# A change to a kernel

A Trainium2 kernel in Tile for eight cores. Each change is traced through the code before it is run; then its result is given, and at the end why.

## The inputs

From the reference program:

~~~python
D_MODEL = 1024
BATCH = 1
SEQ = 256
DEPTH = 1
MEM_LEN = 256
D_CONV = D_MODEL
CONV_KERNEL = 31
D_SHORT = D_MODEL
SHORT_KERNEL = 3
D_POOL = D_MODEL
POOL_WINDOWS = (2, 4, 8, 16)
N_POOL_GROUPS = 4
POOL_GROUP = D_POOL // N_POOL_GROUPS
N_BRANCHES = 3
D_IN_PROJ = 2 * D_CONV + 3 * D_SHORT + D_POOL + N_BRANCHES * D_MODEL
N_XHEADS = 4
XHEAD_DIM = D_MODEL // N_XHEADS
N_EXPERTS = 32
TOP_K = 4
D_EXPERT = D_MODEL
SWIGLU_LIMIT = 7.0
SWIGLU_ALPHA = 1.702
EXPERT_BLOCK = 128
DEEPNORM_ALPHA = float((2 * DEPTH) ** 0.25)
DEEPNORM_BETA = float((8 * DEPTH) ** -0.25)
LN_EPS = 1e-5
kernel_name = "hybrid_conv_pool_xattn_moe_deepnorm"
~~~

The reference program's inputs, by name, type and shape, before any split over the cores:

~~~text
x: bfloat16 [1, 256, 1024]
mem: bfloat16 [1, 256, 1024]
mem_ln_g: bfloat16 [1024]
mem_ln_b: bfloat16 [1024]
w_in: bfloat16 [1, 1024, 9216]
b_in: bfloat16 [1, 9216]
conv_a_w: bfloat16 [1, 31, 1024]
conv_a_b: bfloat16 [1, 1024]
ln_a_g: bfloat16 [1, 1024]
ln_a_b: bfloat16 [1, 1024]
w_a_out: bfloat16 [1, 1024, 1024]
b_a_out: bfloat16 [1, 1024]
conv_b_w: bfloat16 [1, 3, 1024]
w_b_out: bfloat16 [1, 1024, 1024]
pool_w: bfloat16 [1, 4, 256, 256]
pool_scale: bfloat16 [1, 1024]
w_mix_out: bfloat16 [1, 1024, 1024]
ln1_g: bfloat16 [1, 1024]
ln1_b: bfloat16 [1, 1024]
w_xq: bfloat16 [1, 1024, 1024]
w_xk: bfloat16 [1, 1024, 1024]
w_xv: bfloat16 [1, 1024, 1024]
w_xo: bfloat16 [1, 1024, 1024]
ln2_g: bfloat16 [1, 1024]
ln2_b: bfloat16 [1, 1024]
router_w: bfloat16 [1, 1024, 32]
router_b: bfloat16 [1, 32]
w_gu: bfloat16 [1, 32, 1024, 2048]
b_gu: bfloat16 [1, 32, 2048]
w_down: bfloat16 [1, 32, 1024, 1024]
b_down: bfloat16 [1, 32, 1024]
ln3_g: bfloat16 [1, 1024]
ln3_b: bfloat16 [1, 1024]
~~~

## The kernel

This version passes the check below. Parts that the changes do not touch are left out, as marked.

~~~python
from contextlib import ExitStack
import ml_dtypes
import numpy as np
import concourse.bass as bass
from concourse import mybir
BF = mybir.dt.bfloat16
F32 = mybir.dt.float32
HF = mybir.dt.float16
ALU = mybir.AluOpType
AF = mybir.ActivationFunctionType
AX = mybir.AxisListType
ALPHA = float(2 ** 0.25)
EPS = 1e-5
C = 80
NR = 24
NB = 5
DEPTH = 3
ALL = ("core_a", "core_b", "hbm")
HEAD = ("core_a", "core_b")
def input_shard_spec():
    return {
        "conv_a_w": (None, None, ALL),
# ... lines 23 to 39 left out
def _tables():
    p = np.arange(128)
    ident = np.eye(128)
# ... lines 43 to 48 left out
    selh[p, (p // 16 % 2) * 16 + p % 16] = 1.0
    iota = np.broadcast_to(np.arange(C)[None, :], (128, C))
    common = np.concatenate([ident, g4, upper, sel.reshape(128, 64), selh, iota], axis=1).astype(np.float32)
    selq = np.zeros((24, 6, 128))
    for i in range(6):
        for q in range(4):
            selq[i * 4 + q, i, q * 32:(q + 1) * 32] = 1.0
    own = np.zeros((8, 128, 64 + 16 + 128))
    for c in range(8):
        for b in range(2):
            for j in range(16):
                own[c, c * 16 + j, b * 32 + b * 16 + j] = 1.0
        w = 2 ** (c // 2 + 1)
        own[c, :, 64:80] = (np.arange(16) < w)[None, :]
        own[c, :, 80:208] = np.minimum((c % 2) * 128 + np.arange(128) + 1, w)[None, :]
    return common, selq.reshape(24, 768).astype(np.float32), own.astype(np.float32)
def kernel(tc, ins, outs):
    nc = tc.nc
# ... lines 67 to 71 left out
    NCOM = common_np.shape[1]
    pid = nc.partition_id()
    grp = pid // 2
    half = pid % 2
    groups = [list(range(8))]
    def dep(a, b):
        tc.add_manual_dep(a.ins, b.ins.name, mybir.DependencyInfo(mybir.DependencyClass.Sync, mybir.DependencyReason.DATA), reason="order")
    V, S, G, T = nc.vector, nc.scalar, nc.gpsimd, nc.tensor
    es = ExitStack()
    cst = es.enter_context(tc.sbuf_pool(name="cst", bufs=1))
# ... lines 82 to 85 left out
    ep = eps_.enter_context(tc.sbuf_pool(name="ep", bufs=1, side="right"))
    def slot(shape, dt, name):
        return ring.tile(shape, dt, tag="w", name=name)
    r_a = shr.tile([128, 8, 128], HF, name="r_a")
    r_b = shr.tile([128, 8, 128], BF, name="r_b")
    r_mix = shr.tile([128, 1024], BF, name="r_mix")
    r_x1 = shr.tile([128, 8, 128], HF, name="r_x1")
    r_att = shr.tile([128, 1024], HF, name="r_att")
    r_h = shr.tile([128, 2, 1024], HF, name="r_h")
    r_g = shr.tile([128, 2, 32], BF, name="r_g")
    r_ff = shr.tile([128, 2, 1024], BF, name="r_ff")
    recvs = [r_a, r_b, r_mix, r_x1, r_att, r_h, r_g, r_ff]
    hist = []
    def load(out, in_, chain=True):
        d = nc.sync.dma_start(out=out, in_=in_)
        if chain:
            if len(hist) >= DEPTH:
                dep(d, hist[-DEPTH])
            hist.append(d)
        return d
# ... lines 106 to 108 left out
    common = cst.tile([128, NCOM], BF, name="common")
    nc.scalar.dma_start(out=common[:], in_=common_d[:])
    ident = common[:, 0:128]
# ... lines 112 to 115 left out
    prow = ep.tile([64, 128], BF, name="prow")
    V.memset(prow[:], 0.0)
    prow2 = ep.tile([64, 128], BF, name="prow2")
    V.memset(prow2[:], 0.0)
    b_in_src = ins["b_in"][0].rearrange("(k r) -> k r", k=9)
    nc.scalar.dma_start(out=prow[13:44, :], in_=ins["conv_a_w"][0])
    nc.scalar.dma_start(out=prow[44:47, :], in_=ins["conv_b_w"][0])
    nc.scalar.dma_start(out=prow[47:48, :], in_=ins["conv_a_b"][:, :])
    wi01 = slot([128, 2, 8, 128], BF, "wi01")
    wi34 = slot([128, 2, 8, 128], BF, "wi34")
    wi2 = slot([128, 8, 128], BF, "wi2")
    wi = {0: wi01[:, 0], 1: wi01[:, 1], 3: wi34[:, 0], 4: wi34[:, 1], 2: wi2[:]}
    xT = ep.tile([128, 8, 256], BF, tag="cA", name="xT")
    w_in_src = kp(ins["w_in"][0])
    load(wi[0], w_in_src[:, :, bass.ds(pid * 128, 128)])
    load(prow[0:5, :], b_in_src[0:5, bass.ds(pid * 128, 128)], chain=False)
    load(wi[1], w_in_src[:, :, bass.ds(pid * 128 + 1024, 128)])
    load(wi[3], w_in_src[:, :, bass.ds(pid * 128 + 3072, 128)])
    own = cst.tile([128, 208], BF, name="own")
    load(own[:], own_d[bass.ds(pid, 1), :, :].rearrange("o p f -> (o p) f"), chain=False)
    selown = own[:, 0:64].rearrange("p (b m) -> p b m", b=2)
    load(wi[4], w_in_src[:, :, bass.ds(pid * 128 + 4096, 128)])
    load(wi[2], w_in_src[:, :, bass.ds(pid * 128 + 2048, 128)])
    wj = [None] * 4
    def load_wj(i):
        wj[i] = slot([128, 8, 256], BF, "wj")
        load(wj[i][:], w_in_src[:, :, bass.ds(grp * 256 + 5120 + i * 1024, 256)])
    for i, n in enumerate(["ln_a_g", "ln_a_b"]):
        load(prow2[8 * i:8 * i + 8, :], ins[n][0].rearrange("(k r) -> k r", k=8), chain=False)
    for i, n in enumerate(["mem_ln_g", "mem_ln_b"]):
        load(prow2[16 + 8 * i:24 + 8 * i, :], ins[n][:].rearrange("(k r) -> k r", k=8), chain=False)
    for oc in range(2):
        load(prow2[32 + 4 * oc:36 + 4 * oc, :], b_in_src[5:9, bass.ds(grp * 256 + oc * 128, 128)], chain=False)
    load(prow2[40:42, :], ins["b_a_out"][0].rearrange("(k r) -> k r", k=2), chain=False)
    load(prow2[42:44, :], ins["pool_scale"][0].rearrange("(k r) -> k r", k=2), chain=False)
    load_wj(0)
    mem = slot([128, 2, 1024], BF, "mem")
    load(mem[:], ins["mem"][0].rearrange("(b p) d -> p b d", p=128))
    for i in range(1, 4):
        load_wj(i)
    wts = {}
    def load_mat(n, shape, src):
        wts[n] = slot(shape, BF, n)
        load(wts[n][:], kp(src))
        return wts[n]
    wb = load_mat("wb", [128, 8, 256], ins["w_b_out"][0])
    wp = ep.tile([128, 2, 256], BF, name="wp")
    load(wp[:], kp(ins["pool_w"][0, 0]))
    wa = load_mat("wa", [128, 8, 256], ins["w_a_out"][0])
    selq = ep.tile([24, 768], BF, name="selq")
    load(selq[:], selq_d[:], chain=False)
    lnrow = ep.tile([24, 256], BF, name="lnrow")
    for i, n in enumerate(["ln1_g", "ln1_b", "ln2_g", "ln2_b", "ln3_g", "ln3_b"]):
        load(lnrow[4 * i:4 * i + 4, :], ins[n][0].rearrange("(q j) -> q j", q=4), chain=False)
    wmix = load_mat("wmix", [128, 2, 1024], ins["w_mix_out"][0])
    wk = load_mat("wk", [128, 8, 256], ins["w_xk"][0])
    wv = load_mat("wv", [128, 8, 256], ins["w_xv"][0])
    wq = load_mat("wq", [128, 8, 256], ins["w_xq"][0])
    wo = load_mat("wo", [128, 2, 1024], ins["w_xo"][0])
    rwb = ep.tile([128, 8, 32], BF, name="rwb")
    load(rwb[:], kp(ins["router_w"][0]))
    rbb = ep.tile([32, 32], BF, name="rbb")
    load(rbb[:], ins["router_b"][0].partition_broadcast(32), chain=False)
    bgr = ep.tile([64, 128], BF, name="bgr")
    load(bgr[:], ins["b_gu"][0].rearrange("e (n p) -> (e n) p", p=128), chain=False)
    bdn = act.tile([4, 1024], BF, name="bdn")
    load(bdn[:], ins["b_down"][0], chain=False)
    memn = ep.tile([128, 2, 1024], HF, tag="cB", name="memn")
    memT = ep.tile([128, 8, 256], HF, tag="cA", name="memT")
    wqT = ep.tile([128, 2, 1024], BF, tag="cB", name="wqT")
    specs = []
    for e in range(4):
        gsrc = kp(ins["w_gu"][0, e])
        dsrc = kp(ins["w_down"][0, e])
        for n in range(4):
            for h in range(2):
# ... lines 192 to 195 left out
    def load_weights(lo, hi, pool):
        for key, shape, src in specs[lo:hi]:
            t_ = pool.tile(shape, BF, tag="w", name="w")
            load(t_[:], src)
            wt[key] = t_
    load_weights(0, NR, ring)
    cce = ExitStack()
    cc = cce.enter_context(tc.collective(replica_groups=groups, shared_outs=[r[:] for r in recvs], sems=8))
    def send(i, pairs, **kw):
        tot = 0
        for o_, s_ in pairs:
            tot += cc.remote_dma_broadcast_einops(o_, s_, remote_sem=cc.sems[i], **kw)
        return tot
    pse = ExitStack()
    psf = pse.enter_context(tc.psum_pool(name="psf", bufs=1))
    def bank(tag, bufs, dt=F32, shape=None):
        return psf.tile(shape or [128, 512], dt, tag=tag, bufs=bufs, name=tag)
    def gp(dt=F32, shape=None):
        return bank("g", 4, dt, shape)
    mse = ExitStack()
    ET = mybir.EngineType
    mse.enter_context(tc.manual_schedule(engines={ET.PE, ET.Activation, ET.DVE, ET.Pool}))
    onesb = cst.tile([128, 128], BF, name="onesb")
    V.memset(onesb[:], 1.0)
    wz = ep.tile([128, 512], BF, name="wz")
    G.memset(wz[:], 0.0)
    def warm(n):
        pw_ = gp()
        for _ in range(n):
            T.matmul(pw_[:], onesb[:], wz[:], start=True, stop=True)
    warm(9)
    identf = cst.tile([128, 128], F32, name="identf")
    identh = cst.tile([128, 128], HF, name="identh")
    g4f = cst.tile([128, 128], F32, name="g4f")
    nhalf = cst.tile([128, 1], F32, name="nhalf")
    V.memset(nhalf[:], -0.5)
    onesh = cst.tile([128, 128], HF, name="onesh")
    V.memset(onesh[:], 1.0)
    for k2 in range(4):
        pt = gp(BF, [128, 2, 256])
        for kk in range(2):
            for b in range(2):
                T.transpose(pt[:, kk, b * 128:(b + 1) * 128], x[:, b, (2 * k2 + kk) * 128:(2 * k2 + kk + 1) * 128], ident)
        (V.tensor_copy if k2 % 2 else S.copy)(xT[:, 2 * k2:2 * k2 + 2, :], pt[:])
    V.tensor_copy(identh[:], common[:, 0:128])
    ppar = gp(BF, [128, 64])
    T.transpose(ppar[:], prow[:], ident[0:64, 0:64])
    par = cst.tile([128, 64], F32, name="par")
    V.tensor_copy(par[:], ppar[:])
    parh = cst.tile([128, 5], F32, name="parh")
    V.tensor_scalar(parh[:], ppar[:, 0:5], 0.5, None, ALU.mult)
    col = lambda i: par[:, i:i + 1]
    taps = ep.tile([128, 50], BF, name="taps")
    V.tensor_scalar(taps[:, 0:31], par[:, 13:44], 0.5, None, ALU.mult)
    V.tensor_copy(taps[:, 31:34], par[:, 44:47])
    diag = ep.tile([128, 50, 128], BF, name="diag")
    def mkdiag(eng, lo, hi):
        eng.tensor_tensor(
            diag[:, lo:hi, :],
            taps[:, lo:hi].unsqueeze(2).to_broadcast([128, hi - lo, 128]),
            ident.unsqueeze(1).to_broadcast([128, hi - lo, 128]), ALU.mult)
    mkdiag(G, 19, 31)
    mkdiag(V, 0, 19)
    V.tensor_copy(taps[:, 34:50], own[:, 64:80])
    mkdiag(G, 34, 50)
    def proj(w, ps, rhs, n=8):
        for k in range(8):
            T.matmul(ps, w[:, k], rhs[:, k], start=(k == 0), stop=(k == 7))
        return ps
    pa = proj(wi[0], gp(F32, [128, 256])[:], xT[:])
    a1 = ep.tile([128, 256], F32, tag="f0", name="a1")
    S.activation(a1[:], pa, AF.Identity, bias=col(0))
    pa2 = proj(wi[1], gp(F32, [128, 256])[:], xT[:])
    t2 = ep.tile([128, 256], F32, tag="f1", name="t2")
    S.activation(t2[:], pa2, AF.Tanh, bias=parh[:, 1:2], scale=0.5)
    apad = ep.tile([128, 286], HF, name="apad")
    V.memset(apad[:, 0:30], 0.0)
    V.scalar_tensor_tensor(apad[:, 30:286], t2[:], 1.0, a1[:], ALU.add, ALU.mult)
    mkdiag(V, 31, 34)
    pg = proj(wi[3], gp(F32, [128, 256])[:], xT[:])
    gc = ep.tile([128, 256], F32, name="gc")
    S.activation(gc[:], pg, AF.Identity, bias=col(3))
    pc = bank("conv", 1, F32, [128, 256])
    for j in range(31):
        T.matmul(pc[:], diag[:, j, :], apad[:, j:j + 256], start=(j == 0), stop=(j == 30))
    s_a = ep.tile([128, 4, 256], HF, name="s_a")
    S.activation(s_a[:, 0, :], pc[:], AF.Identity, bias=col(47))
    V.tensor_copy(s_a[:, 1:4, :], s_a[:, 0:1, :].to_broadcast([128, 3, 256]))
    inc_a = send(0, [(r_a[:], s_a[:].rearrange("p h (b t) -> p (h b) t", b=2))], rearrange="R p S f -> S p R f")
    pv = proj(wi[4], gp(F32, [128, 256])[:], xT[:])
    upad = ep.tile([128, 258], BF, name="upad")
    V.memset(upad[:, 0:2], 0.0)
    V.scalar_tensor_tensor(upad[:, 2:258], pv, col(4), gc[:], ALU.add, ALU.mult)
    pb = proj(wi[2], gp(F32, [128, 256])[:], xT[:])
    pu = gp(F32, [128, 256])
    for j in range(3):
        T.matmul(pu[:], diag[:, 31 + j, :], upad[:, j:j + 256], start=(j == 0), stop=(j == 2))
    u = ep.tile([128, 256], F32, tag="f0", name="u")
    S.copy(u[:], pu[:])
    s_b = ep.tile([128, 4, 256], BF, name="s_b")
    V.scalar_tensor_tensor(s_b[:, 0, :], pb, col(2), u[:], ALU.add, ALU.mult)
    V.tensor_copy(s_b[:, 1:4, :], s_b[:, 0:1, :].to_broadcast([128, 3, 256]))
    inc_b = send(1, [(r_b[:], s_b[:].rearrange("p h (b t) -> p (h b) t", b=2))], rearrange="R p S f -> S p R f")
    xTh = ep.tile([128, 8, 128], BF, name="xTh")
    V.tensor_copy(xTh[:], xT[:, :, bass.ds(half * 128, 128)])
    ppar2 = gp(BF, [128, 64])
    T.transpose(ppar2[:], prow2[:], ident[0:64, 0:64])
    par2 = cst.tile([128, 64], F32, name="par2")
    V.tensor_copy(par2[:], ppar2[:])
    par2h = cst.tile([128, 40], F32, name="par2h")
    V.tensor_scalar(par2h[:], ppar2[:, 0:40], 0.5, None, ALU.mult)
    acc = bank("acc", 1, F32, [128, 256])
    for q in range(4):
        for b in range(2):
            T.matmul(acc[q * 32:(q + 1) * 32, :], selown[:, b, :], x[:, b, q * 256:(q + 1) * 256], start=(b == 0), stop=False, skip_group_check=True)
    def rstd_small(out, var, eps, scale=1.0):
        t_ = act.tile([128, 1], F32, name="rs_t", bufs=2)
        V.tensor_scalar(t_[:], var, scale, eps, ALU.mult, ALU.add)
        G.tensor_tensor(out, t_[:], nhalf[:], ALU.pow)
    mmvs = []
    for b in range(2):
        mst = ep.tile([128, 2, 6], F32, name="mst", bufs=2)
        for i in range(2):
            V.bn_stats(mst[:, i, :], mem[:, b, i * 512:(i + 1) * 512])
        mmv = ep.tile([128, 2], F32, name="mmv", bufs=2)
        V.bn_aggr(mmv[:], mst[:].rearrange("p a b -> p (a b)"))
        mmvs.append(mmv)
    cc.wait_inc(cc.sems[0], inc_a, acquire=[r_a[:]])
    psm = bank("y", 2, F32, [128, 128])
    for r in range(8):
        T.matmul(psm[:], onesh[:], r_a[:, r, :], start=(r == 0), stop=(r == 7))
    mu = ep.tile([128, 128], HF, name="mu")
    V.tensor_scalar(mu[:], psm[:], 1.0 / 1024, None, ALU.mult)
    dv = ep.tile([128, 8, 128], HF, name="dv")
    sq = ep.tile([128, 8, 128], BF, name="sq")
    for h in range(2):
        hs = slice(4 * h, 4 * h + 4)
        V.tensor_tensor(dv[:, hs], r_a[:, hs], mu[:].unsqueeze(1).to_broadcast([128, 4, 128]), ALU.subtract)
        S.activation(sq[:, hs], dv[:, hs], AF.Square)
    ppad = ep.tile([128, 2, 271], BF, name="ppad")
    V.memset(ppad[:, :, 0:15], 0.0)
    pps = [proj(wj[0][:, :, oc * 128:(oc + 1) * 128], gp(F32, [128, 256])[:], xT[:]) for oc in range(2)]
    pvr = bank("y", 2, F32, [128, 1])
    for r in range(8):
        T.matmul(pvr[:], sq[:, r, :], onesb[:, 0:1], start=(r == 0), stop=(r == 7))
    rsa = ep.tile([128, 1], F32, name="rsa")
    rstd_small(rsa[:], pvr[:], EPS, 1.0 / 1024)
    dgr = ep.tile([128, 128], HF, name="dgr")
    V.tensor_scalar(dgr[:], identh[:], rsa[:], None, ALU.mult)
    for oc in range(2):
        S.activation(ppad[:, oc, 15:271], pps[oc], AF.Identity, bias=par2[:, 32 + 4 * oc:33 + 4 * oc])
    tg = []
    def gate_mm(i):
        pgt_ = gp(F32, [128, 2, 128])
        for oc in range(2):
            proj(wj[1 + i][:, :, oc * 128:(oc + 1) * 128], pgt_[:, oc, :], xTh[:])
        return pgt_
    def gate_act(i, pgt_):
        t_ = ep.tile([128, 2, 128], F32, name=f"tg{i}")
        for oc in range(2):
            S.activation(t_[:, oc, :], pgt_[:, oc, :], AF.Tanh, bias=par2h[:, 33 + i + 4 * oc:34 + i + 4 * oc], scale=0.5)
        tg.append(t_)
    pg0 = gate_mm(0)
    prb = bank("y", 2, F32, [128, 128])
    T.matmul(prb[:], onesh[:], dgr[:], start=True, stop=True)
    rst = ep.tile([128, 128], HF, name="rst")
    V.tensor_copy(rst[:], prb[:])
    gate_act(0, pg0)
    zz = ep.tile([128, 8, 128], HF, name="zz")
    th = ep.tile([128, 8, 128], HF, name="th")
    sl = th
    for h in range(4):
        hs = slice(2 * h, 2 * h + 2)
        V.tensor_tensor(dv[:, hs], dv[:, hs], rst[:].unsqueeze(1).to_broadcast([128, 2, 128]), ALU.mult)
        for r in range(2 * h, 2 * h + 2):
            S.activation(th[:, r, :], dv[:, r, :], AF.Tanh, scale=par2h[:, r:r + 1], bias=par2h[:, 8 + r:9 + r])
            V.tensor_scalar(zz[:, r, :], dv[:, r, :], par2[:, r:r + 1], par2[:, 8 + r:9 + r], ALU.mult, ALU.add)
        if h == 0:
            pph = ep.tile([128, 2, 143], BF, name="pph")
            V.tensor_copy(pph[:], ppad[:, :, bass.ds(half * 128, 143)])
        V.scalar_tensor_tensor(sl[:, hs], th[:, hs], 1.0, zz[:, hs], ALU.add, ALU.mult)
    pg1 = gate_mm(1)
    pg2 = gate_mm(2)
    gate_act(1, pg1)
    gate_act(2, pg2)
    pw = bank("conv", 1, F32, [128, 2, 128])
    for oc in range(2):
        for j in range(16):
            T.matmul(pw[:, oc, :], diag[:, 34 + j, :], pph[:, oc, 15 - j:143 - j], start=(j == 0), stop=(j == 15))
    rcnt = cst.tile([128, 128], F32, name="rcnt")
    V.reciprocal(rcnt[:], own[:, 80:208])
    pm = ep.tile([128, 2, 128], F32, tag="f1", name="pm")
    V.tensor_tensor(pm[:], pw[:], rcnt[:].unsqueeze(1).to_broadcast([128, 2, 128]), ALU.mult)
    pld = ep.tile([128, 2, 128], BF, name="pld")
    V.tensor_tensor(pld[:], pm[:], pph[:, :, 15:143], ALU.subtract)
    cc.wait_inc(cc.sems[1], inc_b, acquire=[r_b[:]])
    pyb = bank("y", 2, F32, [128, 2, 128])
    for oc in range(2):
        for r in range(8):
            T.matmul(pyb[:, oc, :], wb[:, r, oc * 128:(oc + 1) * 128], r_b[:, r, :], start=(r == 0), stop=(r == 7))
    pyc = bank("y", 2, F32, [128, 2, 128])
    for oc in range(2):
        for k in range(2):
            T.matmul(pyc[:, oc, :], wp[:, k, oc * 128:(oc + 1) * 128], pld[:, k, :], start=(k == 0), stop=(k == 1))
    mb = ep.tile([128, 2, 128], F32, tag="m0", name="mb")
    V.scalar_tensor_tensor(mb[:], tg[1][:], 1.0, pyb[:], ALU.add, ALU.mult)
    yc = ep.tile([128, 2, 128], F32, tag="m1", name="yc")
    for oc in range(2):
        V.tensor_scalar(yc[:, oc, :], pyc[:, oc, :], par2[:, 42 + oc:43 + oc], None, ALU.mult)
    pya = bank("y", 2, F32, [128, 2, 128])
    for oc in range(2):
        for r in range(8):
            T.matmul(pya[:, oc, :], wa[:, r, oc * 128:(oc + 1) * 128], sl[:, r, :], start=(r == 0), stop=(r == 7))
    mc = ep.tile([128, 2, 128], F32, tag="m2", name="mc")
    V.scalar_tensor_tensor(mc[:], tg[2][:], 1.0, yc[:], ALU.add, ALU.mult)
    mbc = ep.tile([128, 2, 128], F32, tag="m1", name="mbc")
    V.tensor_tensor(mbc[:], mb[:], mc[:], ALU.add)
    ya = ep.tile([128, 2, 128], F32, tag="m0", name="ya")
    for oc in range(2):
        V.tensor_scalar(ya[:, oc, :], pya[:, oc, :], 0.5, par2[:, 40 + oc:41 + oc], ALU.mult, ALU.add)
    ma = ep.tile([128, 2, 128], F32, tag="m2", name="ma")
    V.scalar_tensor_tensor(ma[:], tg[0][:], 1.0, ya[:], ALU.add, ALU.mult)
    mT = ep.tile([128, 2, 128], BF, name="mT")
    V.tensor_tensor(mT[:], ma[:], mbc[:], ALU.add)
    for b in range(2):
        mrs = ep.tile([128, 1], F32, name="mrs", bufs=2)
        rstd_small(mrs[:], mmvs[b][:, 1:2], EPS)
        G.tensor_scalar(memn[:, b], mem[:, b], mmvs[b][:, 0:1], mrs[:], ALU.subtract, ALU.mult)
    s_mix = ep.tile([128, 1024], BF, name="s_mix")
    for n in range(2):
        pmx = bank("y", 2)
        for oc in range(2):
            T.matmul(pmx[:], mT[:, oc, :], wmix[:, oc, n * 512:(n + 1) * 512], start=(oc == 0), stop=(oc == 1))
        if n:
            S.mul(s_mix[:, 512:1024], pmx[:], 0.5 / ALPHA)
        else:
            V.tensor_scalar(s_mix[:, 0:512], pmx[:], 0.5 / ALPHA, None, ALU.mult)
    inc_mix = send(2, [(r_mix[:], s_mix[:])], rearrange="R (S p) f -> S (R p) f")
    G.tensor_copy(identf[:], common[:, 0:128])
    G.tensor_copy(g4f[:], common[:, 128:256])
    for k2 in range(4):
        pt = gp(HF, [128, 2, 256])
        for kk in range(2):
            for b in range(2):
                T.transpose(pt[:, kk, b * 128:(b + 1) * 128], memn[:, b, (2 * k2 + kk) * 128:(2 * k2 + kk + 1) * 128], identh[:])
        k = 2 * k2
        S.activation(memT[:, k, :], pt[:, 0, :], AF.Identity, bias=par2[:, 24 + k:25 + k], scale=par2[:, 16 + k:17 + k])
        V.tensor_scalar(memT[:, k + 1, :], pt[:, 1, :], par2[:, 17 + k:18 + k], par2[:, 25 + k:26 + k], ALU.mult, ALU.add)
    kT = ep.tile([128, 2, 256], HF, name="kT")
    vT = ep.tile([128, 2, 256], HF, name="vT")
    def kv(w_, d_, sc, kc):
        pk = proj(w_[:, :, kc * 128:(kc + 1) * 128], gp(F32, [128, 256])[:], memT[:])
        S.mul(d_[:, kc, :], pk, sc)
    lnp = []
    for i in range(6):
        pl = gp(F32, [128, 256])
        T.matmul(pl[:], selq[:, i * 128:(i + 1) * 128], lnrow[:], start=True, stop=True)
        t_ = cst.tile([128, 256], BF, name=f"lnp{i}")
        (S.copy if i % 2 else V.tensor_copy)(t_[:], pl[:])
        lnp.append(t_)
    pbg = gp(BF, [128, 64])
    T.transpose(pbg[:], bgr[:], ident[0:64, 0:64])
    bgu = cst.tile([128, 64], F32, name="bgu")
    V.tensor_copy(bgu[:], pbg[:])
    rw = cst.tile([128, 8, 32], F32, name="rw")
    G.tensor_copy(rw[:], rwb[:])
    rb = cst.tile([32, 32], F32, name="rb")
# ... lines 463 to 465 left out
    for kc in range(2):
        for k2 in range(2):
# ... lines 468 to 470 left out
            (S.copy if k2 else V.tensor_copy)(wqT[:, kc, k2 * 512:(k2 + 1) * 512], pt[:].rearrange("p a b -> p (a b)"))
    def selsum_half(ps, src):
        for q in range(4):
            T.matmul(ps[q * 32:(q + 1) * 32, :], selh, src[:, q * 256:(q + 1) * 256], start=False, stop=True, skip_group_check=True)
    def layer_norm(ps, gi, outs_, fill=None):
        eps = EPS / ALPHA ** 2
        st = act.tile([128, 6], F32, tag="lnst", name="lnst")
        V.bn_stats(st[:], ps[:])
        mv = act.tile([128, 2], F32, tag="lnmv", name="lnmv")
# ... lines 480 to 485 left out
        m2 = pst
        nv = act.tile([128, 1], F32, tag="lnnv", name="lnnv")
        V.tensor_scalar(nv[:], m2[:, 0:1], m2[:, 0:1], m2[:, 1:2], ALU.mult, ALU.subtract)
        rs = act.tile([128, 1], F32, tag="lnrs", name="lnrs")
        rstd_small(rs[:], nv[:], eps, -1.0)
        n_ = act.tile([128, 256], F32, tag="lnn", name="lnn")
# ... lines 492 to 494 left out
    def hilo_acc(hi, full, name):
        lo = act.tile([128, 256], HF, name=name)
        V.tensor_tensor(lo[:], full[:], hi[:], ALU.subtract)
        a_ = bank("acc", 1, F32, [128, 256])
        T.matmul(a_[:], identh[:], hi[:], start=True, stop=False, skip_group_check=True)
        T.matmul(a_[:], identh[:], lo[:], start=False, stop=False, skip_group_check=True)
        return a_
    Am = act.tile([128, 8, 256], HF, name="Am")
    def mk_am(lo, hi):
        for k2 in range(lo, hi):
            pA = gp(F32, [128, 2, 256])
            for kk in range(2):
                k = 2 * k2 + kk
                for kc in range(2):
                    T.matmul(pA[:, kk, :], wqT[:, kc, k * 128:(k + 1) * 128], kT[:, kc, :], start=(kc == 0), stop=(kc == 1))
            S.copy(Am[:, 2 * k2:2 * k2 + 2, :], pA[:])
    cc.wait_inc(cc.sems[2], inc_mix, acquire=[r_mix[:]])
    selsum_half(acc, r_mix)
    x1h = act.tile([128, 256], HF, name="x1h")
    x1 = act.tile([128, 256], F32, name="x1")
    def fill1():
        kv(wv, vT, 1.0, 0)
    layer_norm(acc, 0, [x1h[:], x1[:]], fill1)
# ... lines 518 to 522 left out
    s_x1 = act.tile([128, 4, 2, 128], HF, name="s_x1")
# ... lines 524 to 530 left out
    Bm = act.tile([128, 2, 1024], HF, name="Bm")
# ... lines 532 to 537 left out
    eps_.close()
    moe = es.enter_context(tc.sbuf_pool(name="moe", bufs=1, side="right", reuse_waits="tile"))
    ringb = es.enter_context(tc.sbuf_pool(name="ringb", bufs=NB, side="right", reuse_waits="tile"))
    load_weights(NR, NR + NB, ringb)
    load_weights(NR + NB, 48, ring)
    acc2 = hilo_acc(x1h, x1, "x1l")
    cc.wait_inc(cc.sems[3], inc, acquire=[r_x1[:]])
    x1c = act.tile([128, 8, 128], HF, name="x1c")
    for eng, lo, hi in ((V.tensor_copy, 0, 4), (S.copy, 4, 6), (V.tensor_copy, 6, 8)):
# ... lines 547 to 551 left out
    mx = act.tile([128, 1], F32, name="mx")
    V.reduce_max(mx[:], psc[:], AX.X)
    nmx = act.tile([128, 1], F32, name="nmx")
    V.tensor_scalar(nmx[:], mx[:], -1.0, None, ALU.mult)
    pr = act.tile([128, 256], HF, name="pr")
    sm = act.tile([128, 1], F32, name="sm")
# ... lines 558 to 561 left out
    prT = act.tile([128, 2, 128], HF, name="prT")
    V.tensor_copy(prT[:], ppt[:])
    sma = act.tile([128, 1], F32, name="sma")
    V.tensor_scalar(sma[:], sm[:], ALPHA, None, ALU.mult)
    rsm = act.tile([128, 1], F32, name="rsm")
    V.reciprocal(rsm[:], sma[:])
    s_att = act.tile([128, 1024], HF, name="s_att")
# ... lines 569 to 579 left out
    s_h = act.tile([128, 256], HF, name="s_h")
    h = act.tile([128, 256], F32, name="h")
# ... lines 582 to 587 left out
    hT = act.tile([128, 2, 128], F32, name="hT")
# ... lines 589 to 593 left out
    lg = act.tile([32, 32], F32, name="lg")
    V.tensor_tensor(lg[:], plg[:], rb[:], ALU.add)
    t8 = act.tile([32, 8], F32, name="t8")
    V.max(t8[:], lg[:])
    nm8 = act.tile([32, 1], F32, name="nm8")
    V.tensor_scalar(nm8[:], t8[:, 0:1], -1.0, None, ALU.mult)
    ex = act.tile([32, 32], F32, name="ex")
    S.activation(ex[:], lg[:], AF.Exp, bias=nm8[:])
    em = act.tile([32, 32], F32, name="em")
    esum = act.tile([32, 1], F32, name="esum")
    V.scalar_tensor_tensor(em[:], lg[:], t8[:, 3:4], ex[:], ALU.is_ge, ALU.mult, accum_out=esum[:])
    er = act.tile([32, 1], F32, name="er")
    V.reciprocal(er[:], esum[:])
    s_g = act.tile([32, 32], BF, name="s_g")
    V.tensor_scalar(s_g[:], em[:], er[:], None, ALU.mult)
    inc_g = send(6, [(r_g[:], s_g[:])], repeat="R (b p) f -> S (R p) b f", sizes={"b": 2})
    hlo = act.tile([128, 256], HF, name="hlo")
    V.tensor_tensor(hlo[:], h[:], s_h[:], ALU.subtract)
    cc.wait_inc(cc.sems[6], inc_g, acquire=[r_g[:]])
    g4 = moe.tile([128, 2, 4], F32, name="g4")
    V.tensor_copy(g4[:], r_g[:, :, bass.ds(pid * 4, 4)])
    mk = moe.tile([128, 2, 4], BF, name="mk")
# ... lines 616 to 620 left out
    pos = moe.tile([128, 2, 4], F32, name="pos")
    V.tensor_scalar(pos[:], mk[:], -4096.0, 4096.0, ALU.mult, ALU.add)
    V.tensor_tensor(pos[:], pos[:], ppos[:], ALU.add)
    oh = moe.tile([128, 4, 2, C], BF, name="oh")
    gw = moe.tile([128, 4, 2, C], BF, name="gw")
# ... lines 626 to 628 left out
    g4b = moe.tile([128, 2, 4], BF, name="g4b")
    V.tensor_copy(g4b[:], g4[:])
    g4h = moe.tile([128, 2, 4], F32, name="g4h")
# ... lines 632 to 634 left out
    with tc.psum_pool(name="psm", bufs=1, reuse_waits="tile") as pq:
        cc.wait_inc(cc.sems[5], inc_h, acquire=[r_h[:]])
        xg = moe.tile([128, 4, 8, C], HF, name="xg")
        gT = moe.tile([4, 2, 128], BF, name="gT")
        gwT = moe.tile([C, 4, 2, 128], BF, name="gwT")
        yacc = [[pq.tile([128, 512], F32, name=f"ya{b}{n}") for n in range(2)] for b in range(2)]
        def pdt(n, shape=None, dt=F32):
            return pq.tile(shape or [128, 512], dt, tag=f"pd{n}", name=f"pd{n}")
        def gather(e):
            for kh in range(2):
                pgx = pdt(kh, [128, 4, C])
                for k in range(4):
                    for b in range(2):
                        T.matmul(pgx[:, k, :], r_h[:, b, (4 * kh + k) * 128:(4 * kh + k + 1) * 128], oh[:, e, b, :], start=(b == 0), stop=(b == 1))
                (V.tensor_copy if kh else S.copy)(xg[:, e, 4 * kh:4 * kh + 4, :], pgx[:])
        def combine_prep():
            pgt = pdt(0, [4, 2, 128], BF)
            for b in range(2):
# ... lines 653 to 665 left out
        for e in range(4):
            ae = moe.tile([128, 8, C], BF, name="ae", bufs=2)
            for n in range(4):
                pg_ = pq.tile([128, 4, C], F32, name="pgu", bufs=2)
# ... lines 670 to 674 left out
                gub = moe.tile([128, 4, C], BF, name="gub", bufs=2)
# ... lines 676 to 678 left out
                gm = moe.tile([128, 2, C], BF, name="gm", bufs=2)
                V.tensor_scalar(gm[:], gub[:, 0:2, :], 7.0, None, ALU.min)
                tt = moe.tile([128, 2, C], BF, name="tt", bufs=2)
                S.activation(tt[:], gm[:], AF.Tanh, scale=0.851)
                um = moe.tile([128, 2, C], BF, name="um", bufs=2)
                V.tensor_scalar(um[:], gub[:, 2:4, :], 7.0, -7.0, ALU.min, ALU.max)
                ug = moe.tile([128, 2, C], BF, name="ug", bufs=2)
# ... lines 686 to 691 left out
            ye = moe.tile([C, 1024], BF, name="ye", bufs=2)
# ... lines 693 to 701 left out
        s_ff = moe.tile([128, 2, 1024], BF, name="s_ff")
# ... lines 703 to 708 left out
    inc = send(7, [(r_ff[:], s_ff[:])], rearrange="R (S p) b f -> S (R p) b f")
    psf = es.enter_context(tc.psum_pool(name="psl", bufs=1, reuse_waits="tile"))
    acc3 = bank("acc", 1, F32, [128, 256])
    T.matmul(acc3[:], identh[:], s_h[:], start=True, stop=False, skip_group_check=True)
# ... lines 713 to 717 left out
    s_o = moe.tile([128, 256], BF, name="s_o")
    layer_norm(acc3, 4, [s_o[:]])
    cce.close()
    r_outv = moe.tile([128, 2, 1024], BF, name="r_out")
# ... lines 722 to 730 left out
~~~

## The check

Each version is built for the chip and then run in the instruction-level simulator with its race detector on. The run must end, and the outputs must be finite and agree with the reference within bounds. A version can fail by a data race, a semaphore race, a deadlock, NaN or inf, wrong values, a read of memory that it has not written, or a refusal by the build. The simulator fills memory that was never written with NaN and refuses most reads of bytes that still belong to an earlier tile. Tile gives a tile its slot at its first write; tiles of one tag take their slots in the order in which the code first writes them, while other ready work may be reordered; a deadlock over slots is found when the kernel is built. The race detector takes semaphore waits and drains, with what follows from them, as order. Queue order serves between TensorE's matmuls and transposes, except in the row-tile case below; on another engine it does not order a compute instruction's write after an earlier compute instruction's read, whatever the distance. It also counts as data races, when nothing orders them, two engines on one PSUM bank and 32-partition quadrant, reads included; two matmuls from different row tiles of one tiling mode into one bank and quadrant; and two Pool instructions in which different Q7 cores both read or both write the same 16 partitions, the cores being counted from each operand's start partition. A wait on an engine's compute instruction covers its earlier compute instructions. Most reads of SBUF or PSUM bytes last written under another tensor's name are refused, padding included.

## Change 1, to the kernel above

~~~diff
--- before.py
+++ after.py
@@ -59,7 +59,9 @@
             for j in range(16):
                 own[c, c * 16 + j, b * 32 + b * 16 + j] = 1.0
         w = 2 ** (c // 2 + 1)
-        own[c, :, 64:80] = (np.arange(16) < w)[None, :]
+        for i in range(3):
+            own[c, :, 64 + i] = float(w >= 4 << i)
+        own[c, :, 67] = c % 2
         own[c, :, 80:208] = np.minimum((c % 2) * 128 + np.arange(128) + 1, w)[None, :]
     return common, selq.reshape(24, 768).astype(np.float32), own.astype(np.float32)
 def kernel(tc, ins, outs):
@@ -125,12 +127,16 @@
     wi34 = slot([128, 2, 8, 128], BF, "wi34")
     wi2 = slot([128, 8, 128], BF, "wi2")
     wi = {0: wi01[:, 0], 1: wi01[:, 1], 3: wi34[:, 0], 4: wi34[:, 1], 2: wi2[:]}
-    xT = ep.tile([128, 8, 256], BF, tag="cA", name="xT")
+    xTp = ep.tile([128, 8, 272], BF, name="xTp")
+    xT = xTp[:, :, 16:272]
+    V.memset(xTp[:, :, 0:16], 0.0)
     w_in_src = kp(ins["w_in"][0])
     load(wi[0], w_in_src[:, :, bass.ds(pid * 128, 128)])
     load(prow[0:5, :], b_in_src[0:5, bass.ds(pid * 128, 128)], chain=False)
     load(wi[1], w_in_src[:, :, bass.ds(pid * 128 + 1024, 128)])
     load(wi[3], w_in_src[:, :, bass.ds(pid * 128 + 3072, 128)])
+    mem = slot([128, 2, 1024], BF, "mem")
+    load(mem[:], ins["mem"][0].rearrange("(b p) d -> p b d", p=128))
     own = cst.tile([128, 208], BF, name="own")
     load(own[:], own_d[bass.ds(pid, 1), :, :].rearrange("o p f -> (o p) f"), chain=False)
     selown = own[:, 0:64].rearrange("p (b m) -> p b m", b=2)
@@ -149,8 +155,6 @@
     load(prow2[40:42, :], ins["b_a_out"][0].rearrange("(k r) -> k r", k=2), chain=False)
     load(prow2[42:44, :], ins["pool_scale"][0].rearrange("(k r) -> k r", k=2), chain=False)
     load_wj(0)
-    mem = slot([128, 2, 1024], BF, "mem")
-    load(mem[:], ins["mem"][0].rearrange("(b p) d -> p b d", p=128))
     for i in range(1, 4):
         load_wj(i)
     wts = {}
@@ -181,7 +185,7 @@
     bdn = act.tile([4, 1024], BF, name="bdn")
     load(bdn[:], ins["b_down"][0], chain=False)
     memn = ep.tile([128, 2, 1024], HF, tag="cB", name="memn")
-    memT = ep.tile([128, 8, 256], HF, tag="cA", name="memT")
+    memT = ep.tile([128, 8, 256], HF, name="memT")
     wqT = ep.tile([128, 2, 1024], BF, tag="cB", name="wqT")
     specs = []
     for e in range(4):
@@ -236,7 +240,7 @@
         for kk in range(2):
             for b in range(2):
                 T.transpose(pt[:, kk, b * 128:(b + 1) * 128], x[:, b, (2 * k2 + kk) * 128:(2 * k2 + kk + 1) * 128], ident)
-        (V.tensor_copy if k2 % 2 else S.copy)(xT[:, 2 * k2:2 * k2 + 2, :], pt[:])
+        (V.tensor_copy if k2 % 2 else S.copy)(xTp[:, 2 * k2:2 * k2 + 2, 16:272], pt[:])
     V.tensor_copy(identh[:], common[:, 0:128])
     ppar = gp(BF, [128, 64])
     T.transpose(ppar[:], prow[:], ident[0:64, 0:64])
@@ -245,10 +249,10 @@
     parh = cst.tile([128, 5], F32, name="parh")
     V.tensor_scalar(parh[:], ppar[:, 0:5], 0.5, None, ALU.mult)
     col = lambda i: par[:, i:i + 1]
-    taps = ep.tile([128, 50], BF, name="taps")
+    taps = ep.tile([128, 34], BF, name="taps")
     V.tensor_scalar(taps[:, 0:31], par[:, 13:44], 0.5, None, ALU.mult)
     V.tensor_copy(taps[:, 31:34], par[:, 44:47])
-    diag = ep.tile([128, 50, 128], BF, name="diag")
+    diag = ep.tile([128, 34, 128], BF, name="diag")
     def mkdiag(eng, lo, hi):
         eng.tensor_tensor(
             diag[:, lo:hi, :],
@@ -256,58 +260,26 @@
             ident.unsqueeze(1).to_broadcast([128, hi - lo, 128]), ALU.mult)
     mkdiag(G, 19, 31)
     mkdiag(V, 0, 19)
-    V.tensor_copy(taps[:, 34:50], own[:, 64:80])
-    mkdiag(G, 34, 50)
+    xTh = ep.tile([128, 8, 144], BF, name="xTh")
+    G.tensor_copy(xTh[:], xTp[:, :, bass.ds(half * 128, 144)])
+    ownf = cst.tile([128, 4], F32, name="ownf")
+    G.tensor_copy(ownf[:], own[:, 64:68])
     def proj(w, ps, rhs, n=8):
         for k in range(8):
             T.matmul(ps, w[:, k], rhs[:, k], start=(k == 0), stop=(k == 7))
         return ps
-    pa = proj(wi[0], gp(F32, [128, 256])[:], xT[:])
+    pa = proj(wi[0], gp(F32, [128, 256])[:], xT)
     a1 = ep.tile([128, 256], F32, tag="f0", name="a1")
     S.activation(a1[:], pa, AF.Identity, bias=col(0))
-    pa2 = proj(wi[1], gp(F32, [128, 256])[:], xT[:])
+    pa2 = proj(wi[1], gp(F32, [128, 256])[:], xT)
     t2 = ep.tile([128, 256], F32, tag="f1", name="t2")
     S.activation(t2[:], pa2, AF.Tanh, bias=parh[:, 1:2], scale=0.5)
     apad = ep.tile([128, 286], HF, name="apad")
     V.memset(apad[:, 0:30], 0.0)
     V.scalar_tensor_tensor(apad[:, 30:286], t2[:], 1.0, a1[:], ALU.add, ALU.mult)
     mkdiag(V, 31, 34)
-    pg = proj(wi[3], gp(F32, [128, 256])[:], xT[:])
-    gc = ep.tile([128, 256], F32, name="gc")
-    S.activation(gc[:], pg, AF.Identity, bias=col(3))
-    pc = bank("conv", 1, F32, [128, 256])
-    for j in range(31):
-        T.matmul(pc[:], diag[:, j, :], apad[:, j:j + 256], start=(j == 0), stop=(j == 30))
-    s_a = ep.tile([128, 4, 256], HF, name="s_a")
-    S.activation(s_a[:, 0, :], pc[:], AF.Identity, bias=col(47))
-    V.tensor_copy(s_a[:, 1:4, :], s_a[:, 0:1, :].to_broadcast([128, 3, 256]))
-    inc_a = send(0, [(r_a[:], s_a[:].rearrange("p h (b t) -> p (h b) t", b=2))], rearrange="R p S f -> S p R f")
-    pv = proj(wi[4], gp(F32, [128, 256])[:], xT[:])
-    upad = ep.tile([128, 258], BF, name="upad")
-    V.memset(upad[:, 0:2], 0.0)
-    V.scalar_tensor_tensor(upad[:, 2:258], pv, col(4), gc[:], ALU.add, ALU.mult)
-    pb = proj(wi[2], gp(F32, [128, 256])[:], xT[:])
-    pu = gp(F32, [128, 256])
-    for j in range(3):
-        T.matmul(pu[:], diag[:, 31 + j, :], upad[:, j:j + 256], start=(j == 0), stop=(j == 2))
-    u = ep.tile([128, 256], F32, tag="f0", name="u")
-    S.copy(u[:], pu[:])
-    s_b = ep.tile([128, 4, 256], BF, name="s_b")
-    V.scalar_tensor_tensor(s_b[:, 0, :], pb, col(2), u[:], ALU.add, ALU.mult)
-    V.tensor_copy(s_b[:, 1:4, :], s_b[:, 0:1, :].to_broadcast([128, 3, 256]))
-    inc_b = send(1, [(r_b[:], s_b[:].rearrange("p h (b t) -> p (h b) t", b=2))], rearrange="R p S f -> S p R f")
-    xTh = ep.tile([128, 8, 128], BF, name="xTh")
-    V.tensor_copy(xTh[:], xT[:, :, bass.ds(half * 128, 128)])
-    ppar2 = gp(BF, [128, 64])
-    T.transpose(ppar2[:], prow2[:], ident[0:64, 0:64])
-    par2 = cst.tile([128, 64], F32, name="par2")
-    V.tensor_copy(par2[:], ppar2[:])
-    par2h = cst.tile([128, 40], F32, name="par2h")
-    V.tensor_scalar(par2h[:], ppar2[:, 0:40], 0.5, None, ALU.mult)
-    acc = bank("acc", 1, F32, [128, 256])
-    for q in range(4):
-        for b in range(2):
-            T.matmul(acc[q * 32:(q + 1) * 32, :], selown[:, b, :], x[:, b, q * 256:(q + 1) * 256], start=(b == 0), stop=False, skip_group_check=True)
+    rcnt = cst.tile([128, 128], F32, name="rcnt")
+    V.reciprocal(rcnt[:], own[:, 80:208])
     def rstd_small(out, var, eps, scale=1.0):
         t_ = act.tile([128, 1], F32, name="rs_t", bufs=2)
         V.tensor_scalar(t_[:], var, scale, eps, ALU.mult, ALU.add)
@@ -320,6 +292,52 @@
         mmv = ep.tile([128, 2], F32, name="mmv", bufs=2)
         V.bn_aggr(mmv[:], mst[:].rearrange("p a b -> p (a b)"))
         mmvs.append(mmv)
+    for b in range(2):
+        mrs = ep.tile([128, 1], F32, name="mrs", bufs=2)
+        rstd_small(mrs[:], mmvs[b][:, 1:2], EPS)
+        V.tensor_scalar(memn[:, b], mem[:, b], mmvs[b][:, 0:1], mrs[:], ALU.subtract, ALU.mult)
+    pg = proj(wi[3], gp(F32, [128, 256])[:], xT)
+    gc = ep.tile([128, 256], F32, name="gc")
+    S.activation(gc[:], pg, AF.Identity, bias=col(3))
+    pc = bank("conv", 1, F32, [128, 256])
+    for j in range(31):
+        T.matmul(pc[:], diag[:, j, :], apad[:, j:j + 256], start=(j == 0), stop=(j == 30))
+    s_a = ep.tile([128, 4, 256], HF, name="s_a")
+    S.activation(s_a[:, 0, :], pc[:], AF.Identity, bias=col(47))
+    V.tensor_copy(s_a[:, 1:4, :], s_a[:, 0:1, :].to_broadcast([128, 3, 256]))
+    inc_a = send(0, [(r_a[:], s_a[:].rearrange("p h (b t) -> p (h b) t", b=2))], rearrange="R p S f -> S p R f")
+    pv = proj(wi[4], gp(F32, [128, 256])[:], xT)
+    upad = ep.tile([128, 258], BF, name="upad")
+    V.memset(upad[:, 0:2], 0.0)
+    V.scalar_tensor_tensor(upad[:, 2:258], pv, col(4), gc[:], ALU.add, ALU.mult)
+    pb = proj(wi[2], gp(F32, [128, 256])[:], xT)
+    pu = gp(F32, [128, 256])
+    for j in range(3):
+        T.matmul(pu[:], diag[:, 31 + j, :], upad[:, j:j + 256], start=(j == 0), stop=(j == 2))
+    u = ep.tile([128, 256], F32, tag="f0", name="u")
+    S.copy(u[:], pu[:])
+    s_b = ep.tile([128, 4, 256], BF, name="s_b")
+    V.scalar_tensor_tensor(s_b[:, 0, :], pb, col(2), u[:], ALU.add, ALU.mult)
+    V.tensor_copy(s_b[:, 1:4, :], s_b[:, 0:1, :].to_broadcast([128, 3, 256]))
+    inc_b = send(1, [(r_b[:], s_b[:].rearrange("p h (b t) -> p (h b) t", b=2))], rearrange="R p S f -> S p R f")
+    ppar2 = gp(BF, [128, 64])
+    T.transpose(ppar2[:], prow2[:], ident[0:64, 0:64])
+    par2 = cst.tile([128, 64], F32, name="par2")
+    V.tensor_copy(par2[:], ppar2[:])
+    par2h = cst.tile([128, 40], F32, name="par2h")
+    V.tensor_scalar(par2h[:], ppar2[:, 0:40], 0.5, None, ALU.mult)
+    acc = bank("acc", 1, F32, [128, 256])
+    for q in range(4):
+        for b in range(2):
+            T.matmul(acc[q * 32:(q + 1) * 32, :], selown[:, b, :], x[:, b, q * 256:(q + 1) * 256], start=(b == 0), stop=False, skip_group_check=True)
+    for k2 in range(4):
+        pt = gp(HF, [128, 2, 256])
+        for kk in range(2):
+            for b in range(2):
+                T.transpose(pt[:, kk, b * 128:(b + 1) * 128], memn[:, b, (2 * k2 + kk) * 128:(2 * k2 + kk + 1) * 128], identh[:])
+        k = 2 * k2
+        S.activation(memT[:, k, :], pt[:, 0, :], AF.Identity, bias=par2[:, 24 + k:25 + k], scale=par2[:, 16 + k:17 + k])
+        V.tensor_scalar(memT[:, k + 1, :], pt[:, 1, :], par2[:, 17 + k:18 + k], par2[:, 25 + k:26 + k], ALU.mult, ALU.add)
     cc.wait_inc(cc.sems[0], inc_a, acquire=[r_a[:]])
     psm = bank("y", 2, F32, [128, 128])
     for r in range(8):
@@ -331,24 +349,27 @@
     for h in range(2):
         hs = slice(4 * h, 4 * h + 4)
         V.tensor_tensor(dv[:, hs], r_a[:, hs], mu[:].unsqueeze(1).to_broadcast([128, 4, 128]), ALU.subtract)
-        S.activation(sq[:, hs], dv[:, hs], AF.Square)
-    ppad = ep.tile([128, 2, 271], BF, name="ppad")
-    V.memset(ppad[:, :, 0:15], 0.0)
-    pps = [proj(wj[0][:, :, oc * 128:(oc + 1) * 128], gp(F32, [128, 256])[:], xT[:]) for oc in range(2)]
+        if h == 0:
+            S.activation(sq[:, hs], dv[:, hs], AF.Square)
+        else:
+            V.tensor_tensor(sq[:, hs], dv[:, hs], dv[:, hs], ALU.mult)
+    pps = [proj(wj[0][:, :, oc * 128:(oc + 1) * 128], gp(F32, [128, 144])[:], xTh[:]) for oc in range(2)]
     pvr = bank("y", 2, F32, [128, 1])
     for r in range(8):
         T.matmul(pvr[:], sq[:, r, :], onesb[:, 0:1], start=(r == 0), stop=(r == 7))
     rsa = ep.tile([128, 1], F32, name="rsa")
     rstd_small(rsa[:], pvr[:], EPS, 1.0 / 1024)
+    pph = ep.tile([128, 2, 144], F32, name="pph")
+    for oc in range(2):
+        S.activation(pph[:, oc], pps[oc], AF.Identity, bias=par2[:, 32 + 4 * oc:33 + 4 * oc])
+    V.tensor_scalar(pph[:, :, 0:16], pph[:, :, 0:16], ownf[:, 3:4], None, ALU.mult)
     dgr = ep.tile([128, 128], HF, name="dgr")
     V.tensor_scalar(dgr[:], identh[:], rsa[:], None, ALU.mult)
-    for oc in range(2):
-        S.activation(ppad[:, oc, 15:271], pps[oc], AF.Identity, bias=par2[:, 32 + 4 * oc:33 + 4 * oc])
     tg = []
     def gate_mm(i):
         pgt_ = gp(F32, [128, 2, 128])
         for oc in range(2):
-            proj(wj[1 + i][:, :, oc * 128:(oc + 1) * 128], pgt_[:, oc, :], xTh[:])
+            proj(wj[1 + i][:, :, oc * 128:(oc + 1) * 128], pgt_[:, oc, :], xTh[:, :, 16:144])
         return pgt_
     def gate_act(i, pgt_):
         t_ = ep.tile([128, 2, 128], F32, name=f"tg{i}")
@@ -361,86 +382,80 @@
     rst = ep.tile([128, 128], HF, name="rst")
     V.tensor_copy(rst[:], prb[:])
     gate_act(0, pg0)
+    pg1 = gate_mm(1)
+    pg2 = gate_mm(2)
     zz = ep.tile([128, 8, 128], HF, name="zz")
     th = ep.tile([128, 8, 128], HF, name="th")
     sl = th
-    for h in range(4):
+    def nrm(h):
         hs = slice(2 * h, 2 * h + 2)
         V.tensor_tensor(dv[:, hs], dv[:, hs], rst[:].unsqueeze(1).to_broadcast([128, 2, 128]), ALU.mult)
         for r in range(2 * h, 2 * h + 2):
             S.activation(th[:, r, :], dv[:, r, :], AF.Tanh, scale=par2h[:, r:r + 1], bias=par2h[:, 8 + r:9 + r])
-            V.tensor_scalar(zz[:, r, :], dv[:, r, :], par2[:, r:r + 1], par2[:, 8 + r:9 + r], ALU.mult, ALU.add)
-        if h == 0:
-            pph = ep.tile([128, 2, 143], BF, name="pph")
-            V.tensor_copy(pph[:], ppad[:, :, bass.ds(half * 128, 143)])
+            (V, G)[r % 2].tensor_scalar(zz[:, r, :], dv[:, r, :], par2[:, r:r + 1], par2[:, 8 + r:9 + r], ALU.mult, ALU.add)
+    def silu(h):
+        hs = slice(2 * h, 2 * h + 2)
         V.scalar_tensor_tensor(sl[:, hs], th[:, hs], 1.0, zz[:, hs], ALU.add, ALU.mult)
-    pg1 = gate_mm(1)
-    pg2 = gate_mm(2)
+    nrm(0)
+    nrm(1)
+    silu(0)
+    nrm(2)
+    silu(1)
+    nrm(3)
+    silu(2)
+    silu(3)
     gate_act(1, pg1)
     gate_act(2, pg2)
-    pw = bank("conv", 1, F32, [128, 2, 128])
-    for oc in range(2):
-        for j in range(16):
-            T.matmul(pw[:, oc, :], diag[:, 34 + j, :], pph[:, oc, 15 - j:143 - j], start=(j == 0), stop=(j == 15))
-    rcnt = cst.tile([128, 128], F32, name="rcnt")
-    V.reciprocal(rcnt[:], own[:, 80:208])
+    ws = [ep.tile([128, 2, 144], F32, name=f"ws{i}", tag=f"ws{i % 2}") for i in range(4)]
+    V.tensor_tensor(ws[0][:, :, 1:144], pph[:, :, 1:144], pph[:, :, 0:143], ALU.add)
+    lo = 1
+    for i in range(3):
+        d_ = 2 << i
+        lo += d_
+        V.scalar_tensor_tensor(ws[i + 1][:, :, lo:144], ws[i][:, :, lo - d_:144 - d_], ownf[:, i:i + 1], ws[i][:, :, lo:144], ALU.mult, ALU.add)
     pm = ep.tile([128, 2, 128], F32, tag="f1", name="pm")
-    V.tensor_tensor(pm[:], pw[:], rcnt[:].unsqueeze(1).to_broadcast([128, 2, 128]), ALU.mult)
+    V.tensor_tensor(pm[:], ws[3][:, :, 16:144], rcnt[:].unsqueeze(1).to_broadcast([128, 2, 128]), ALU.mult)
     pld = ep.tile([128, 2, 128], BF, name="pld")
-    V.tensor_tensor(pld[:], pm[:], pph[:, :, 15:143], ALU.subtract)
+    V.tensor_tensor(pld[:], pm[:], pph[:, :, 16:144], ALU.subtract)
     cc.wait_inc(cc.sems[1], inc_b, acquire=[r_b[:]])
-    pyb = bank("y", 2, F32, [128, 2, 128])
+    pyb = bank("conv", 1, F32, [128, 2, 128])
     for oc in range(2):
         for r in range(8):
             T.matmul(pyb[:, oc, :], wb[:, r, oc * 128:(oc + 1) * 128], r_b[:, r, :], start=(r == 0), stop=(r == 7))
-    pyc = bank("y", 2, F32, [128, 2, 128])
+    pya = [bank("y", 2, F32, [128, 128]) for _ in range(2)]
+    for r in range(8):
+        for oc in range(2):
+            T.matmul(pya[oc][:], wa[:, r, oc * 128:(oc + 1) * 128], sl[:, r, :], start=(r == 0), stop=(r == 7))
+    pyc = gp(F32, [128, 2, 128])
     for oc in range(2):
         for k in range(2):
             T.matmul(pyc[:, oc, :], wp[:, k, oc * 128:(oc + 1) * 128], pld[:, k, :], start=(k == 0), stop=(k == 1))
     mb = ep.tile([128, 2, 128], F32, tag="m0", name="mb")
     V.scalar_tensor_tensor(mb[:], tg[1][:], 1.0, pyb[:], ALU.add, ALU.mult)
+    ya = ep.tile([128, 2, 128], F32, tag="m3", name="ya")
     yc = ep.tile([128, 2, 128], F32, tag="m1", name="yc")
     for oc in range(2):
-        V.tensor_scalar(yc[:, oc, :], pyc[:, oc, :], par2[:, 42 + oc:43 + oc], None, ALU.mult)
-    pya = bank("y", 2, F32, [128, 2, 128])
+        S.activation(ya[:, oc, :], pya[oc][:], AF.Identity, bias=par2[:, 40 + oc:41 + oc], scale=0.5)
     for oc in range(2):
-        for r in range(8):
-            T.matmul(pya[:, oc, :], wa[:, r, oc * 128:(oc + 1) * 128], sl[:, r, :], start=(r == 0), stop=(r == 7))
-    mc = ep.tile([128, 2, 128], F32, tag="m2", name="mc")
-    V.scalar_tensor_tensor(mc[:], tg[2][:], 1.0, yc[:], ALU.add, ALU.mult)
-    mbc = ep.tile([128, 2, 128], F32, tag="m1", name="mbc")
-    V.tensor_tensor(mbc[:], mb[:], mc[:], ALU.add)
-    ya = ep.tile([128, 2, 128], F32, tag="m0", name="ya")
-    for oc in range(2):
-        V.tensor_scalar(ya[:, oc, :], pya[:, oc, :], 0.5, par2[:, 40 + oc:41 + oc], ALU.mult, ALU.add)
+        S.mul(yc[:, oc, :], pyc[:, oc, :], par2[:, 42 + oc:43 + oc])
+    mT = ep.tile([128, 2, 128], BF, name="mT")
     ma = ep.tile([128, 2, 128], F32, tag="m2", name="ma")
     V.scalar_tensor_tensor(ma[:], tg[0][:], 1.0, ya[:], ALU.add, ALU.mult)
-    mT = ep.tile([128, 2, 128], BF, name="mT")
-    V.tensor_tensor(mT[:], ma[:], mbc[:], ALU.add)
-    for b in range(2):
-        mrs = ep.tile([128, 1], F32, name="mrs", bufs=2)
-        rstd_small(mrs[:], mmvs[b][:, 1:2], EPS)
-        G.tensor_scalar(memn[:, b], mem[:, b], mmvs[b][:, 0:1], mrs[:], ALU.subtract, ALU.mult)
+    V.tensor_tensor(mb[:], mb[:], ma[:], ALU.add)
+    mc = ep.tile([128, 2, 128], F32, tag="m4", name="mc")
+    for oc in range(2):
+        V.scalar_tensor_tensor(mc[:, oc], tg[2][:, oc], 1.0, yc[:, oc], ALU.add, ALU.mult)
+        V.tensor_tensor(mT[:, oc], mc[:, oc], mb[:, oc], ALU.add)
     s_mix = ep.tile([128, 1024], BF, name="s_mix")
-    for n in range(2):
-        pmx = bank("y", 2)
-        for oc in range(2):
-            T.matmul(pmx[:], mT[:, oc, :], wmix[:, oc, n * 512:(n + 1) * 512], start=(oc == 0), stop=(oc == 1))
-        if n:
-            S.mul(s_mix[:, 512:1024], pmx[:], 0.5 / ALPHA)
-        else:
-            V.tensor_scalar(s_mix[:, 0:512], pmx[:], 0.5 / ALPHA, None, ALU.mult)
+    pmx = [bank("y", 2) for _ in range(2)]
+    for oc in range(2):
+        for n in range(2):
+            T.matmul(pmx[n][:], mT[:, oc, :], wmix[:, oc, n * 512:(n + 1) * 512], start=(oc == 0), stop=(oc == 1))
+    V.tensor_scalar(s_mix[:, 0:512], pmx[0][:], 0.5 / ALPHA, None, ALU.mult)
+    S.mul(s_mix[:, 512:1024], pmx[1][:], 0.5 / ALPHA)
     inc_mix = send(2, [(r_mix[:], s_mix[:])], rearrange="R (S p) f -> S (R p) f")
     G.tensor_copy(identf[:], common[:, 0:128])
     G.tensor_copy(g4f[:], common[:, 128:256])
-    for k2 in range(4):
-        pt = gp(HF, [128, 2, 256])
-        for kk in range(2):
-            for b in range(2):
-                T.transpose(pt[:, kk, b * 128:(b + 1) * 128], memn[:, b, (2 * k2 + kk) * 128:(2 * k2 + kk + 1) * 128], identh[:])
-        k = 2 * k2
-        S.activation(memT[:, k, :], pt[:, 0, :], AF.Identity, bias=par2[:, 24 + k:25 + k], scale=par2[:, 16 + k:17 + k])
-        V.tensor_scalar(memT[:, k + 1, :], pt[:, 1, :], par2[:, 17 + k:18 + k], par2[:, 25 + k:26 + k], ALU.mult, ALU.add)
     kT = ep.tile([128, 2, 256], HF, name="kT")
     vT = ep.tile([128, 2, 256], HF, name="vT")
     def kv(w_, d_, sc, kc):
~~~

### Trace

1. Hunks in order.
 - `_tables`: own columns 64..66 become flags, 67 becomes the half, 68..79 are now zero.
 - `xT` becomes a view of `xTp` [128,8,272] with 16 zeroed columns; tag cA goes.
 - `mem` load moves before `own`; ring order changes.
 - `memT` gets its own slot.
 - Transposed x goes to `xTp[..., 16:272]`.
 - `taps` and `diag` shrink to 34; `xTh` [128,8,144] and `ownf` are written by Pool; `rcnt` moves up.
 - Memory norm (`mrs`, `memn`) moves before the convolution, with `memn` now on DVE; memT transposes move before the `r_a` wait.
 - Half of `sq` goes to DVE; `pps` is 144 wide; `pph` is F32 and masked.
 - The SiLU loop is split; odd `zz` go to Pool; gate matmuls move up.
 - The pool matmuls become DVE sums in `ws`.
 - `pyb` takes bank conv, `pya` two y banks, `pyc` a g bank; `ya` and `yc` go to ScalarE; tags m3, m4 are new; `pmx` takes two y banks.

2. Flags. `float(w >= 4 << i)` shifts first, so it compares w with 4, 8, 16. Cores 0,1 have w=2: 0,0,0. Cores 2,3 have w=4: 1,0,0. Cores 6,7 have w=16: 1,1,1. Column 67 is `c % 2`, equal to `half`. `selown` uses only columns 0..63 and `rcnt` 80..207, neither altered.

3. Token window. `xTp[:, :, bass.ds(half * 128, 144)]`: half 0 reads 0..143, which is 16 zeros and tokens 0..127; half 1 reads 128..271, tokens 112..255, ending exactly at 272. `V.memset(xTp[:, :, 0:16], 0.0)` writes the pad and four copies write pairs k=0..7, all before the read. Gates use `xTh[:, :, 16:144]`, the same 128 tokens as before.

4. Is the history right at half 0? The projection of zeros plus bias leaves the bias in columns 0..15; multiplying by `ownf[:, 3:4]` = 0 clears them. At half 1 the factor is 1. The new operand is F32 [128,1], a legal pointer scalar, written by `G.tensor_copy(ownf[:], own[:, 64:68])`.

5. Window sums by hand. ws0 is written on 1..143. i=0: d=2, lo=3, reads ws0[1:142] and [3:144], both 141 wide. i=1: d=4, lo=7, reads ws1[3:140] and [7:144], 137 wide. i=2: d=8, lo=15, reads ws2[7:136] and [15:144], 129 wide. `pm` reads ws3[16:144]. No read falls below the written start, so no stale column is touched. With flags 1,1,1 column c sums c-15..c; with zeros it keeps two terms. `pph[:, :, 16:144]` is the current token.

6. Slots of `ws`: does making four tiles at once on two tags jam? The slot is taken at first write: ws0, ws1, then ws2 takes ws0's slot. ws2's instruction reads only ws1, and ws0's last read was the ws1 instruction. ws3 reuses ws1 after ws2's instruction has read it. Nothing needs two tiles of one tag, so no cycle.

7. PSUM g, four banks. Four memT `pt` tiles, then pps0, pps1, pg0, pg1, pg2, pyc. pg2 needs pps0's bank, freed by the `pph` activation, which ScalarE issues before `gate_act(0)` and which waits on PE work already queued and on par2. pyc takes pps1's bank, freed likewise. pps0 needs pt0 freed by its S and V readers, which depend only on transposes and par2. No cycle.

8. Banks y and conv. y order: psm, pvr, prb, pya0, pya1, pmx0, pmx1. pya0 waits for pvr's reader, pya1 for the `rst` copy; pmx0, pmx1 wait for the two `ya` activations, which need pya and par2. Interleaved groups with `start=(r == 0)` sit in separate banks, so one start does not clear the other's bits; the Trainium skill's PSUM page states the clear is one bank by the quadrants written. conv: pc is read by ScalarE long before pyb.

9. S and V both read halves of each memT `pt`. That is one bank, and the PSUM page counts reads against reads as collisions. Tile serializes two engines on one bank within a tensor, which closes it.

10. Ring. First writes: wi01, wi34, mem, wi2, wj0 and onward, with x where its unseen line puts it. Sixteen tiles at most precede the expert loads, so the first reused slots come later. mem is released by the two `memn` ops, which need mem, `mmvs` and `mrs`. `mrs` needs Pool, whose earlier work includes the `wz` memset, diag, `xTh` and `ownf`. The queue waits on nothing that waits on it.

11. DVE to Pool and back: `rs_t` has two buffers, so the `rsa` call waits for Pool's first pow, already issued. `memn` is the first writer of cB and wqT the second, after the transposes. Odd `zz` on Pool and even on DVE are disjoint rows; `silu` waits for both. All Pool operands start at partition 0, so no cross-core sharing of partitions arises. In-place `mb`, `pph` and `sl` cover the identical elements.

12. Operand rules. Pool reads no PSUM: `xTh`, `ownf`, `zz` sources are SBUF. `S.mul(yc, pyc, par2[...])` gives a [128,1] scale; the ScalarE page allows a per-partition pointer scale. m0: `mb`; m1: `yc`; m2: `ma`; m3: `ya`; m4: `mc`, one tile each. `mT` = gates times branches: ya = 0.5·pya + bias, as before.

13. Space, ep growth in bytes: xTp/cA +256, memT +4096, diag -4096, taps -32, ppad -1084, pph +580, ws +2304, xTh +256, m3 and m4 +2048; about +4.3 KB. Fixed parts: ring 98304, shr 18560, printed cst near 9100, printed act near 24500. ep after the change is near 63300 if x sits in the ring. That sums to about 214000 against 212992 (about 208 KiB), if all act tiles are reserved beside ep.

14. Correction to 13: much of act (`x1l`, `x1c`, `pr`, `prT`, `s_att`, `h`, `hT` and others, about 9 KB) is first written after `eps_.close()`. If those bytes may lie where ep was, the peak is near 205000 and fits. How pools reserve is not printed, and pool lines and several tiles are left out, so the total cannot be settled. It remains the main doubt.

15. Weighing. No race, cycle, stale read or wrong number follows from the printed lines. The riskiest new access is the `ws` chain on shared tags; the `lo += d_` line keeps every read inside written columns. A refusal for SBUF space is the only open fault and rests on unseen reservation. The version is expected to pass.

Verdict before the run: it passes the check (chance of passing: 70 in 100).

### Result

The version was refused by the build.

~~~text
ValueError: Not enough space for pool "ep" with 61.90625 kb per partition, max_allocated=0 in MemoryType.SB. There was 60.9375 kb per partition left
Pool allocated at kernel.py:99
~~~

## Trying a fix

Step 13 counted this overflow, which step 14 left as a doubt: "ep" needs 61.90625 kb, 60.9375 kb is left, 992 bytes short. `memT`'s own 4096 bytes cause it. Its writes follow the last `xTp` read, `pb`'s projection, so both can share tag cA.

~~~diff
--- before.py
+++ after.py
@@ -128,5 +128,5 @@
     wi2 = slot([128, 8, 128], BF, "wi2")
     wi = {0: wi01[:, 0], 1: wi01[:, 1], 3: wi34[:, 0], 4: wi34[:, 1], 2: wi2[:]}
-    xTp = ep.tile([128, 8, 272], BF, name="xTp")
+    xTp = ep.tile([128, 8, 272], BF, tag="cA", name="xTp")
     xT = xTp[:, :, 16:272]
     V.memset(xTp[:, :, 0:16], 0.0)
@@ -186,5 +186,5 @@
     load(bdn[:], ins["b_down"][0], chain=False)
     memn = ep.tile([128, 2, 1024], HF, tag="cB", name="memn")
-    memT = ep.tile([128, 8, 256], HF, name="memT")
+    memT = ep.tile([128, 8, 256], HF, tag="cA", name="memT")
     wqT = ep.tile([128, 2, 1024], BF, tag="cB", name="wqT")
     specs = []
~~~

One 4352-byte slot replaces 4352 plus 4096, so "ep" falls from 61.90625 to 57.90625 kb, about 3 kb under the limit. The first `memT` write now waits for the projections and the Pool copy into `xTh`, all issued earlier and none needing `memT`, so no cycle arises. The four k2 steps write all of `memT` before it is read. A fault that the refusal hid elsewhere in the large change is the remaining risk. Chance of passing: 83 in 100.

The patched version passed the check.

The run confirms the space cure; the patched version was not run on a chip. The patch cures the fault for the check. It gives up the separate slot for `memT`, but the earlier transposes stay. Those transposes already follow `pb` on TensorE, and every `memT` write waits for them. The slot of `memT` is not the only cause of the overflow: it is one term of a sum, and other added tags are larger than the 992 missing bytes too. Another place, not run: put `ya` on f0 and `mc` on f1, where `u` and `pm` are no longer read, which frees 2,048 bytes.

## Why change 1 failed

By the message and the code, each tag without `bufs=` holds one slot of its largest tile in a `bufs=1` pool, and the whole pool must fit beside the open ones. Before the change, tag `cA` held `xT` and `memT` in one slot and `ep` took 59,072 bytes, 3,360 below its limit. The net growth of 4,320 exceeded that by 960, and the new `ownf` in `cst` takes one more 32-byte unit from the space left to `ep`, which makes the 992.

On a chip. The build refuses this version, so no program exists and nothing reaches a chip.

The trace in hindsight. Step 14 went wrong. Step 13 had reached "about 214000 against 212992", an excess of roughly a thousand bytes where the message gives 992, and had `ep` at "near 63300" against 63,392. Step 14 set that aside because much of `act` "is first written after `eps_.close()`", assuming that a pool's bytes are charged at a tile's first write. First write decides which slot a tile gets, not the pool's size. Step 15 took its verdict of a pass from that.

The printed code shows `act` in use on both sides of the close: `bdn` and `rs_t` before it, `x1c` and `hT` after it, all from one pool. The two pools are open together, so the full size of `act` counts. The same code opens `moe` and `ringb` only after `eps_.close()`, which is how space is handed over between pools.

Step 13 also left `ppad` and `pph` unpadded. Its listed terms sum to 4,328; the sum padded to 32-byte units is 4,320.

To carry over. When a change splits a shared tag, adds a tag, widens a tag's largest tile or raises `bufs`, sum every slot of all pools of that memory open together, including tiles first written later. Do not discount a pool's bytes because some of its tiles are written after another pool closes.
